# A change to a kernel

A Trainium2 kernel in Tile for eight cores. Each change is traced through the code before it is run; then its result is given, and at the end why.

## The inputs

From the reference program:

~~~python
D_MODEL = 1024
BATCH = 1
SEQ = 512
DEPTH = 2
HEAD_DIM = 64
N_SLOTS = 8
DILATED_GROUPS = ((128, 1), (512, 4), (2048, 16))
N_GROUPS = len(DILATED_GROUPS)
HALF_SPAN = 64
BLK = 64
ATT_WIDTH = N_SLOTS * HEAD_DIM
QKV_WIDTH = N_GROUPS * 3 * ATT_WIDTH
ALIBI_MAX = 8.0
POOL_WINDOWS = (2, 4, 8, 16)
POOL_GROUP = 128
POOL_WIDTH = len(POOL_WINDOWS) * POOL_GROUP
IN_WIDTH = QKV_WIDTH + POOL_WIDTH + 2 * D_MODEL
D_FF = -(-8 * D_MODEL // (3 * 256)) * 256
ALPHA = (2 * DEPTH) ** 0.25
BETA = (8 * DEPTH) ** -0.25
LN_EPS = 1e-5
N_MOD = 6
kernel_name = "hybrid_dilated_attn_pool_deepnorm_adaln"
_drawn_inputs = setup_float32
def setup_float32(seed: int = 0) -> dict:
    key = jax.random.key(0)
    ks = jax.random.split(key, 20)
    f32 = jnp.float32
    nrm = lambda k, shape, s: jax.random.normal(k, shape, f32) * s
    L = DEPTH
    return {
        "x": nrm(ks[0], (BATCH, SEQ, D_MODEL), 1.0),
        "c": nrm(ks[1], (BATCH, D_MODEL), 1.0),
        "w_ada": nrm(ks[2], (L, D_MODEL, N_MOD * D_MODEL), 0.2 * D_MODEL ** -0.5),
        "b_ada": nrm(ks[3], (L, N_MOD * D_MODEL), 0.01),
        "w_in": nrm(ks[4], (L, D_MODEL, IN_WIDTH), D_MODEL ** -0.5),
        "w_pool_mix": nrm(ks[5], (L, len(POOL_WINDOWS), POOL_GROUP, POOL_GROUP), POOL_GROUP ** -0.5),
        "pool_scale": 1.0 + nrm(ks[6], (L, POOL_WIDTH), 0.1),
        "w_att_out": nrm(ks[7], (L, ATT_WIDTH, D_MODEL), ATT_WIDTH ** -0.5),
        "w_pool_out": nrm(ks[8], (L, POOL_WIDTH, D_MODEL), POOL_WIDTH ** -0.5),
        "w_o": nrm(ks[9], (L, D_MODEL, D_MODEL), BETA * D_MODEL ** -0.5),
        "ln1_g": 1.0 + nrm(ks[10], (L, D_MODEL), 0.05),
        "ln1_b": nrm(ks[11], (L, D_MODEL), 0.02),
        "w_ffn_in": nrm(ks[12], (L, D_MODEL, 2 * D_FF), D_MODEL ** -0.5),
        "w_ffn_out": nrm(ks[13], (L, D_FF, D_MODEL), BETA * D_FF ** -0.5),
        "ln2_g": 1.0 + nrm(ks[14], (L, D_MODEL), 0.05),
        "ln2_b": nrm(ks[15], (L, D_MODEL), 0.02),
    }
def setup_float32(seed=0):
    import zlib
    import numpy as np
    out = dict(_drawn_inputs(seed))
    spreads = {}
    factors = {'b_ada': 6.908}
    for name, (base, spread) in spreads.items():
        noise = np.random.default_rng([zlib.crc32(name.encode()), seed]).standard_normal(out[name].shape)
        drawn = base * np.exp(spread * noise) if base else spread * noise
        out[name] = __import__('jax').numpy.asarray(drawn.astype(out[name].dtype))
    for name, factor in factors.items():
        out[name] = (out[name] * factor).astype(out[name].dtype)
    return out
def setup_inputs():
    return {k: jnp.asarray(v).astype(jnp.bfloat16) for k, v in setup_float32(0).items()}
~~~

## The kernel

This version passes the check below. Parts that the changes do not touch are left out, as marked.

~~~python
# ... lines 1 to 4 stand in the diff
import concourse.tile as tile
from concourse import mybir
BF = mybir.dt.bfloat16
F32 = mybir.dt.float32
ALU = mybir.AluOpType
AF = mybir.ActivationFunctionType
AX = mybir.AxisListType
ET = mybir.EngineType
GROUPS = [list(range(8))]
L = 2
D = 1024
# ... lines 16 to 19 left out
SET_EXP = "exp_and_others"
SET_LN = "natural_log_exp_and_others"
# ... lines 22 to 30 left out
def _tables():
    l1 = np.arange(128)
# ... lines 33 to 35 left out
    for ph in range(4):
# ... lines 37 to 44 left out
        for i, (a, pk) in enumerate(nat):
# ... lines 46 to 74 left out
def kernel(tc, ins, outs):
# ... lines 76 to 82 left out
    eye_d = nc.inline_tensor(eye_np, name="eye")
    pid = nc.sync.partition_id()
    V, A, G, T = nc.vector, nc.scalar, nc.gpsimd, nc.tensor
    with contextlib.ExitStack() as stack:
        stack.enter_context(tc.manual_schedule())
        cst = stack.enter_context(tc.sbuf_pool(name="cst", bufs=1))
        wts = stack.enter_context(tc.sbuf_pool(name="wts", bufs=2))
        act = stack.enter_context(tc.sbuf_pool(name="act", bufs=1))
        rot = stack.enter_context(tc.sbuf_pool(name="rot", bufs=2))
        psp = stack.enter_context(tc.psum_pool(name="psp", bufs=8))
        def ps(name, shape=(128, 512), dt=F32):
            return psp.tile(list(shape), dt, name=name, tag="ps")
        rows = cst.tile([128, 2, 128], BF, name="rows")
        V.memset(rows[:], 0.0)
# ... lines 97 to 112 stand in the diff
        w_in, wap, wpo, mix, w_o, w_fi, w_fo = [], [], [], [], [], [], []
        def w_in_view(l):
            v = ins["w_in"][l].rearrange("(k p) n -> p k n", p=128)
            return v, v[:, :, 0:4608].rearrange("p k (g j n) -> p k g j n", g=3, j=3)
        QK = ((0, 0, 0), (64, 1, 0), (128, 0, 1), (192, 1, 1), (256, 2, 0), (320, 2, 1))
        def load_qk(l, which):
            v, qkv = w_in_view(l)
            if len(w_in) == l:
                w_in.append(wts.tile([128, 8, 896], BF, name=f"w_in{l}", tag="w_in"))
            t = w_in[l]
            for lo, g, j in which:
                nc.sync.dma_start(out=t[:, :, lo : lo + 64], in_=qkv[:, :, g, j, bass.ds(pid * 64, 64)])
        def load_v(l):
            v, qkv = w_in_view(l)
            t = w_in[l]
            nc.sync.dma_start(out=t[:, :, 384:448], in_=qkv[:, :, 0, 2, bass.ds(pid * 64, 64)])
            nc.sync.dma_start(out=t[:, :, 448:512], in_=v[:, :, bass.ds(pid * 64 + 4608, 64)])
            for lo, g in ((512, 1), (576, 2)):
                nc.sync.dma_start(out=t[:, :, lo : lo + 64], in_=qkv[:, :, g, 2, bass.ds(pid * 64, 64)])
        def load_gates(l):
            v, qkv = w_in_view(l)
            t = w_in[l]
            for a in range(2):
                for i in range(2):
                    nc.sync.dma_start(
                        out=t[:, 4 * i : 4 * i + 4, 640 + a * 128 : 768 + a * 128],
                        in_=v[:, 4 * i : 4 * i + 4, bass.ds(pid * 128 + (5120 + 1024 * a), 128)],
                    )
        def load_mid(l):
            t = wts.tile([128, 8, 128], BF, name=f"wap{l}", tag="wap")
            nc.sync.dma_start(out=t[0:64, :, :], in_=ins["w_att_out"][l].rearrange("(r p) n -> p r n", p=64)[:, :, bass.ds(pid * 128, 128)])
            wap.append(t)
            t = wts.tile([128, 4, 128], BF, name=f"wpo{l}", tag="wpo")
            nc.sync.dma_start(out=t[:], in_=ins["w_pool_out"][l].rearrange("(g p) n -> p g n", p=128)[:, :, bass.ds(pid * 128, 128)])
            wpo.append(t)
            t = wts.tile([128, 4, 128], BF, name=f"mix{l}", tag="mix")
            nc.sync.dma_start(out=t[:], in_=ins["w_pool_mix"][l].rearrange("g c d -> c g d"))
            mix.append(t)
            t = wts.tile([128, D], BF, name=f"w_o{l}", tag="w_o")
            nc.sync.dma_start(out=t[:], in_=ins["w_o"][l])
            w_o.append(t)
        def load_ffn(l):
# ... lines 155 to 165 left out
            w_fo.append(t)
        ngate = [0]
        def dma_gate(src):
            t = cst.tile([1, 16], src.dtype, name=f"gate{ngate[0]}")
            ngate[0] += 1
            nc.sync.dma_start(out=t[:], in_=src)
        load_qk(0, QK[0:3])
# ... lines 173 to 178 stand in the diff
        V.memset(mean_w[:], 1.0 / D)
        mean_f = cst.tile([128, 128], F32, name="mean_f")
        V.memset(mean_f[:], 1.0 / D)
        mvs = []
        for h in range(2):
            t = cst.tile([128, 32], BF, name=f"mv{h}")
# ... lines 185 to 188 left out
        G.memset(wcol[:], 0.0)
        qk01 = [act.tile([128, 640], BF, name=f"{n}01") for n in ("q", "k")]
        qk2 = [act.tile([128, 512], BF, name=f"{n}2") for n in ("q", "k")]
        for t in qk01:
            V.memset(t[:, 0:16], 0.0)
            V.memset(t[:, 528:544], 0.0)
# ... lines 195 to 212 stand in the diff
            for j in range(8 * n):
                T.matmul(p[:, j : j + 1], ada[l][:, (8 * lo + j) * 128 : (8 * lo + j + 1) * 128], scb[:], start=True, stop=True)
            mine = cst.tile([128, 8 * n], F32, name=f"pmm{l}{lo}")
            V.tensor_copy(mine[:], p[:, 0 : 8 * n])
            return mine
        def mod_gather(l, lo, n, mine):
            every = cst.tile([128, 8, 8 * n], F32, name=f"pme{l}{lo}")
            with tc.collective(replica_groups=GROUPS, shared_outs=[every[:]], sems=1) as cc:
                inc = cc.remote_dma_broadcast_einops(every[:], mine[:], remote_sem=cc.sems[0], repeat="R p f -> S p R f")
                cc.wait_inc(cc.sems[0], inc, acquire=[every[:]])
            return every
        def mod_finish(l, lo, n, every):
            tot = cst.tile([128, 8 * n], F32, name=f"pmt{l}{lo}")
            V.tensor_reduce(out=tot[:], in_=every[:].rearrange("p r f -> p f r"), axis=AX.X, op=ALU.add)
            for m in range(lo, lo + n):
                one = 1.0 if m in (1, 2, 4, 5) else 0.0
                V.scalar_tensor_tensor(
# ... lines 230 to 235 stand in the diff
                self.cm = tc.collective(replica_groups=GROUPS, shared_outs=[t[:] for t in dsts], sems=2)
                self.cc = self.cm.__enter__()
            def go(self, h, src, **pattern):
                d = self.dsts[h][:]
                inc = self.cc.remote_dma_broadcast_einops(d, src, remote_sem=self.cc.sems[h], **pattern)
# ... lines 241 to 256 left out
        class Prep:
            def __init__(self, name, i, g, b, s1=None, s0=None):
                self.i, self.double = i, s1 is not None
                if self.double:
                    gs = cst.tile([128, 8], F32, name=f"gs{i}")
# ... lines 262 to 267 stand in the diff
                    ag = cst.tile([128, 8], F32, name=f"ag{i}")
                    V.tensor_scalar(out=ag[:], in0=g, scalar1=ALPHA, scalar2=None, op0=ALU.mult)
# ... lines 270 to 276 stand in the diff
        class Boundary:
            def __init__(self, name, h, prep):
                self.name, self.h, self.p = name, h, prep
            def sums(self, xres, rcv):
                yps = ps(f"y_{self.name}", (128, 8, 32))
                T.matmul(yps[:], eye[:], xres[:], start=True, stop=False, **kw)
                for r in range(8):
                    T.matmul(yps[:], eye[:], rcv[:, r, :].rearrange("p (m t) -> p m t", m=8), start=False, stop=r == 7, **kw)
                y = self.y = rot.tile([128, 8, 2, 32], BF, name="ysq")
                A.activation(out=y[:, :, 0, :], in_=yps[:], func=AF.Copy)
                V.tensor_tensor(out=y[:, :, 1, :], in0=y[:, :, 0, :], in1=y[:, :, 0, :], op=ALU.mult)
                self.yg = rot.tile([128, 8, 32], BF, name="yg")
# ... lines 289 to 340 stand in the diff
            def bc(self, t):
                return t[:].unsqueeze(1).to_broadcast([128, 8, 32])
            def output(self, out_view=None):
                q = ps(f"q_{self.name}", (128, 8, 32))
                for k in range(8):
                    T.matmul(q[:, k, :], self.p.rowst[:, k, :], mvs[self.h][:], start=True, stop=True)
                if not self.p.double:
# ... lines 348 to 356 left out
            def residual(self):
                mb = self.small("mb", BF)
                V.tensor_copy(mb[:], self.ms[:])
                cen = rot.tile([128, 8, 32], BF, name="cen")
                V.tensor_tensor(out=cen[:], in0=self.y[:, :, 0, :], in1=self.bc(mb), op=ALU.subtract)
                V.tensor_tensor(out=cen[:], in0=cen[:], in1=self.bc(self.rb), op=ALU.mult)
                V.tensor_tensor(out=cen[:], in0=cen[:], in1=self.p.ag[:], op=ALU.mult)
                x = rot.tile([128, 8, 32], BF, name=f"xres{self.h}")
                V.tensor_tensor(out=x[:], in0=cen[:], in1=self.p.ab[:], op=ALU.add)
                return x
# ... lines 367 to 370 left out
        def h_tiles(name):
            return [act.tile([128, 8, 256], BF, name=f"hT{h}_{name}", tag=f"hT{h}") for h in range(2)]
        tx = ps("tx", (128, 8, 64), BF)
        for k in range(8):
            T.transpose(tx[:, k, :], xin[:, k * 128 : (k + 1) * 128], eye[0:64, 0:64])
# ... lines 376 to 381 stand in the diff
            T.matmul(est[:], mean_w[:], ey[:, k, :, :], start=k == 0, stop=k == 7)
        pmm = mod_partial(0, 0, 2)
# ... lines 384 to 389 stand in the diff
        V.scalar_tensor_tensor(out=ev[:], in0=est[:, 1, :], scalar=EPS, in1=emsq[:], op0=ALU.add, op1=ALU.subtract)
        A.activation(out=er[:], in_=ev[:], func=AF.Ln)
        A.activation(out=erb[:], in_=er[:], func=AF.Exp, scale=-0.5)
        A.preload_act_table_set(SET_EXP)
        ez = act.tile([128, 8, 64], BF, name="ez")
        V.tensor_tensor(out=ez[:], in0=ey[:, :, 0, :], in1=est[:, 0, :].unsqueeze(1).to_broadcast([128, 8, 64]), op=ALU.subtract)
        V.tensor_tensor(out=ez[:], in0=ez[:], in1=erb[:].unsqueeze(1).to_broadcast([128, 8, 64]), op=ALU.mult)
        mod_finish(0, 0, 2, every)
        hT = h_tiles("l0")
        ex = Exchange(hT)
        xres = []
        for h in range(2):
            t = slice(32 * h, 32 * h + 32)
            w = rot.tile([128, 8, 32], BF, name="w")
            V.tensor_tensor(out=w[:], in0=ez[:, :, t], in1=mod[:, 0, 1, :].unsqueeze(2).to_broadcast([128, 8, 32]), op=ALU.mult)
            hh = rot.tile([128, 8, 32], BF, name="hown")
            V.tensor_tensor(out=hh[:], in0=w[:], in1=mod[:, 0, 0, :].unsqueeze(2).to_broadcast([128, 8, 32]), op=ALU.add)
            ex.go(h, flat(hh), **GATHER)
        ex.close()
        for h in range(2):
            x = rot.tile([128, 8, 32], BF, name=f"xres{h}")
# ... lines 411 to 426 stand in the diff
        colB = cst.tile([128, 128], F32, name="colB")
        V.tensor_copy(colB[:], tB[:])
        lnv = colB[:, 0:64].rearrange("p (i l k) -> p i l k", i=4, l=2)
        bnds = [(lnv[:, 0, 0, :], lnv[:, 1, 0, :]), (lnv[:, 2, 0, :], lnv[:, 3, 0, :]), (lnv[:, 0, 1, :], lnv[:, 1, 1, :])]
        prod = cst.tile([128, 3, 5, 8], F32, name="prod")
        for i, (g, b) in enumerate(bnds):
            V.tensor_copy(prod[:, i, 0, :], g)
            V.tensor_copy(prod[:, i, 1, :], b)
            for j, (x0, x1) in enumerate(((g, g), (g, b), (b, b))):
# ... lines 436 to 445 stand in the diff
            s = cst.tile([128, 4, 8, 128], BF, name=f"stat{i}", tag="stat", bufs=2)
            for j in range(4):
                G.tensor_copy(s[:, j, :, :], stat_cols[i][:, j, :].unsqueeze(2).to_broadcast([128, 8, 128]))
            stat.append(s)
        def make_cols(i):
            g, b = bnds[i]
# ... lines 452 to 461 left out
            V.tensor_scalar(out=cols[:, 2, :], in0=prod[:, i, 2, :], scalar1=h2[:], scalar2=sc2, op0=ALU.subtract, op1=ALU.mult)
            gb = cst.tile([128, 8], F32, name=f"gb{i}")
            V.tensor_scalar(out=gb[:], in0=prod[:, i, 3, :], scalar1=K(3), scalar2=sc2, op0=ALU.subtract, op1=ALU.mult)
            gk = cst.tile([128, 8], F32, name=f"gk{i}")
# ... lines 466 to 495 stand in the diff
                self.kc = act.tile([64, 8, 4, 16], BF, name=f"kc{l}", tag="kc")
                self.vT0 = act.tile([128, 8, 4, 16], BF, name=f"vT0{l}", tag="vT0")
                self.vT1 = act.tile([128, 4, 8, 16], BF, name=f"vT1{l}", tag="vT1")
# ... lines 499 to 501 left out
            def inproj(self, h, b):
# ... lines 503 to 507 left out
                pv = p[:].rearrange("p (r e j) -> p r e j", r=8, e=2)
                phase = lambda t: t.rearrange("p (e r j) -> p r e j", e=2, r=8)
                f2 = slice(2 * h, 2 * h + 2)
                if b == 0:
                    A.activation(out=phase(qk01[0][:, 16 + 256 * h : 272 + 256 * h]), in_=pv, func=AF.Copy)
                elif b == 1:
                    V.tensor_copy(phase(qk01[1][:, 16 + 256 * h : 272 + 256 * h]), pv)
                    A.activation(out=self.kc[:, :, f2, :], in_=pv[0:64], func=AF.Copy)
                elif b == 2:
                    A.activation(out=phase(qk2[0][64:128, 256 * h : 256 * h + 256]), in_=pv[0:64], func=AF.Copy)
                    V.tensor_copy(phase(qk2[1][64:128, 256 * h : 256 * h + 256]), pv[64:128])
# ... lines 519 to 538 stand in the diff
                            q01[0:64, n0 + 32 * s : n0 + 32 * s + 32],
                            k01[0:64, 32 * s : 32 * s + 512].rearrange("d (p w) -> d p w", p=4)[:, :, 0:64],
                            start=True, stop=True,
# ... lines 542 to 562 stand in the diff
            def scores(self, half):
                l = self.l
                q01, k01 = qk01
                q2, k2 = qk2
                pA, pB = ps(f"tA{l}{half}"), ps(f"tB{l}{half}")
                phs = (2 * half, 2 * half + 1)
# ... lines 569 to 586 left out
                for i, ph in enumerate(phs):
                    n0, m0 = 16 + 128 * ph, 128 * ph
# ... lines 589 to 620 left out
            def pooling(self):
# ... lines 622 to 635 left out
            def values(self, half):
# ... lines 637 to 639 left out
                first = set()
# ... lines 641 to 644 left out
                for g in (1, 2):
                    for dst in (po, pz):
                        for i in range(2):
                            ph = 2 * half + i
# ... lines 649 to 664 left out
            def pool_weights(self):
                l = self.l
                pmx = ps(f"pmx{l}", (128, 4, 128), BF)
                for g in range(4):
                    T.transpose(pmx[:, g, :], mix[l][:, g, :], eye[:])
                mixs = rot.tile([128, 4, 128], BF, name="mixs", bufs=1)
                V.tensor_tensor(
                    out=mixs[:], in0=pmx[:], in1=colB[:, 64 + 4 * l : 68 + 4 * l].unsqueeze(2).to_broadcast([128, 4, 128]), op=ALU.mult
                )
                self.mixs = mixs
# ... lines 675 to 700 left out
        def partial(name, terms, part, lo=0, hi=4):
            for i in range(lo, hi):
# ... lines 703 to 707 left out
                dst = part[:, :, 2 * i : 2 * i + 2, :].rearrange("p s m t -> p m s t")
                src = p[:].rearrange("p (m s t) -> p m s t", m=2, s=8)
                if i % 2 == 0:
                    A.activation(out=dst, in_=src, func=AF.Copy)
                else:
                    V.tensor_copy(dst, src)
        def part_tiles(name):
            return [act.tile([128, 8, 8, 32], BF, name=f"{name}{h}", tag=f"part{h}") for h in range(2)]
        def rcv_tiles(name):
# ... lines 717 to 723 stand in the diff
            for a in range(2):
                p = ps(f"f{l}{h}{i}{a}", (128, 256))
                for k in range(8):
                    T.matmul(p[0:n, :], w_fi[l][:, k, a, 128 * i : 128 * i + n], hv[:, :, k, :], start=k == 0, stop=k == 7)
                pp.append(p)
                if a == 0:
                    t = rot.tile([128, 256], BF, name="ft")
# ... lines 731 to 738 stand in the diff
        def ffn_terms(l, hid):
            def term(i):
# ... lines 741 to 874 stand in the diff
                pend = bds[1]
        fall = [wts.tile([32, 8, D], BF, name=f"fall{h}", tag=("w_in", "w_fi")[h], bufs=(2, 1)[h]) for h in range(2)]
        ov = out[0].rearrange("(r j f) d -> j f r d", r=8, f=4)
        ex = Exchange(fall)
        def finish(h, o):
            to = ps(f"to{h}", (32, D), BF)
            for k in range(8):
                T.transpose(to[:, 128 * k : 128 * k + 128], o[:, k, :], eye[:])
            fin = act.tile([32, D], BF, name=f"fin{h}", tag=f"hT{h}")
            A.activation(out=fin[:], in_=to[:], func=AF.Copy)
# ... lines 885 to 891 stand in the diff
        finish(1, bds[1].output())
        ex.close()
~~~

## The check

Each version is built for the chip and then run in the instruction-level simulator with its race detector on. The run must end, and the outputs must be finite and agree with the reference within bounds. A version can fail by a data race, a semaphore race, a deadlock, NaN or inf, wrong values, a read of memory that it has not written, or a refusal by the build. The simulator fills memory that was never written with NaN and refuses most reads of bytes that still belong to an earlier tile. Tile gives a tile its slot at its first write; tiles of one tag take their slots in the order in which the code first writes them, while other ready work may be reordered; a deadlock over slots is found when the kernel is built.

## Change 1, to the kernel above

~~~diff
--- before.py
+++ after.py
@@ -1,4 +1,5 @@
 import contextlib
+import itertools
 import numpy as np
 import ml_dtypes
 import concourse.bass as bass
@@ -97,16 +98,17 @@
         A.preload_act_table_set(SET_EXP)
         eye = cst.tile([128, 128], BF, name="eye")
         A.dma_start(out=eye[:], in_=eye_d[:, :])
-        nc.sync.dma_start(out=rows[0:1, 0, :], in_=ins["c"][:, :])
         xin = act.tile([64, D], BF, name="xin")
         A.dma_start(out=xin[:], in_=ins["x"][0])
-        nc.sync.dma_start(out=rows[32:128, 0, :], in_=ins["b_ada"].rearrange("l (m p) -> (l m) p", p=128))
         def load_ada(l, ms):
             t = ada[l]
             for m in ms:
                 nc.sync.dma_start(out=t[:, m * D : (m + 1) * D], in_=ins["w_ada"][l][:, m * D : (m + 1) * D])
         ada = [wts.tile([128, 6 * D], BF, name=f"ada{l}", tag="ada", bufs=1) for l in range(1)]
+        ccol = cst.tile([128, 1], BF, name="ccol")
+        nc.sync.dma_start(out=ccol[:], in_=ins["c"].rearrange("o p -> p o"))
         load_ada(0, (0, 1))
+        nc.sync.dma_start(out=rows[32:128, 0, :], in_=ins["b_ada"].rearrange("l (m p) -> (l m) p", p=128))
         for i, nm in enumerate(("ln1_g", "ln1_b", "ln2_g", "ln2_b")):
             G.dma_start(out=rows[i * 16 : i * 16 + 16, 1, :], in_=ins[nm].rearrange("l (k p) -> (l k) p", p=128))
         G.dma_start(out=rows[64:72, 1, :], in_=ins["pool_scale"].rearrange("l (g p) -> (l g) p", p=128))
@@ -173,6 +175,9 @@
         tsd = act.tile([128, 1280], BF, name="tsd", tag="apR0")
         ttd = act.tile([128, 512], BF, name="ttd", tag="apR1")
         slp = cst.tile([128, 3], F32, name="slp")
+        warm_src = cst.tile([128, 512], BF, name="warm_src")
+        G.memset(warm_src[:], 0.0)
+        uid = itertools.count()
         ones = cst.tile([128, 128], BF, name="ones")
         V.memset(ones[:], 1.0)
         mean_w = cst.tile([128, 128], BF, name="mean_w")
@@ -195,18 +200,14 @@
         dms = [act.tile([128, 160], BF, name=f"dm{i}") for i in range(4)]
         for t in dms:
             G.memset(t[:], 0.0)
-        tA = ps("tA", (128, 128), BF)
-        T.transpose(tA[:], rows[:, 0, :], eye[:])
-        colA = cst.tile([128, 128], F32, name="colA")
-        V.tensor_copy(colA[:], tA[:])
-        bada = colA[:, 32:128].rearrange("p (l m k) -> p l m k", l=2, m=6)
         th = cst.tile([128, 1], F32, name="th")
-        A.activation(out=th[:], in_=colA[:, 0:1], func=AF.Tanh, scale=0.5)
+        A.activation(out=th[:], in_=ccol[:], func=AF.Tanh, scale=0.5)
         sc = cst.tile([128, 1], F32, name="sc")
-        V.scalar_tensor_tensor(out=sc[:], in0=th[:], scalar=1.0, in1=colA[:, 0:1], op0=ALU.add, op1=ALU.mult)
+        V.scalar_tensor_tensor(out=sc[:], in0=th[:], scalar=1.0, in1=ccol[:], op0=ALU.add, op1=ALU.mult)
         scb = cst.tile([128, 1], BF, name="scb")
         V.tensor_scalar(out=scb[:], in0=sc[:], scalar1=0.5, scalar2=None, op0=ALU.mult)
-        A.preload_act_table_set(SET_LN)
+        colA = cst.tile([128, 128], F32, name="colA")
+        bada = colA[:, 32:128].rearrange("p (l m k) -> p l m k", l=2, m=6)
         mod = cst.tile([128, L, 6, 8], F32, name="mod")
         def mod_partial(l, lo, n):
             p = ps(f"pm{l}{lo}")
@@ -230,6 +231,10 @@
                     out=mod[:, l, m, :], in0=tot[:, (m - lo) * 8 : (m - lo) * 8 + 8], scalar=one, in1=bada[:, l, m, :], op0=ALU.add, op1=ALU.add
                 )
         kw = dict(skip_group_check=True)
+        def warm(n):
+            p = ps(f"warm{next(uid)}")
+            for _ in range(n):
+                T.matmul(p[:], eye[:], warm_src[:], start=True, stop=True)
         class Exchange:
             def __init__(self, dsts):
                 self.dsts = dsts
@@ -262,6 +267,8 @@
                     V.tensor_tensor(out=gs[:], in0=g, in1=s1, op=ALU.mult)
                     bs = cst.tile([128, 8], F32, name=f"bs{i}")
                     V.tensor_tensor(out=bs[:], in0=b, in1=s1, op=ALU.mult)
+                    V.scalar_tensor_tensor(out=bs[:], in0=s1, scalar=kk[:, i, 1:2], in1=bs[:], op0=ALU.mult, op1=ALU.subtract)
+                    V.tensor_scalar(out=bs[:], in0=bs[:], scalar1=-1.0, scalar2=None, op0=ALU.mult)
                     self.rowst = make_rows(name, [gs[:], bs[:], s1])
                     self.ge = expand(f"ge{name}", gs[:], "ge")
                     self.sh = expand(f"sh{name}", s0, "sh")
@@ -270,7 +277,7 @@
                     ab = cst.tile([128, 8], F32, name=f"ab{i}")
                     V.tensor_scalar(out=ab[:], in0=b, scalar1=ALPHA, scalar2=None, op0=ALU.mult)
                     self.ag, self.ab = expand(f"age{i}", ag[:], "age"), expand(f"abe{i}", ab[:], "abe")
-                    self.stat, self.c4, self.k1 = stat[i], c4[:, i : i + 1], kk[:, i, 1:2]
+                    self.stat, self.c4 = stat[i], c4[:, i : i + 1]
                 else:
                     self.rowst = make_rows(name, [g, b])
                     self.ge = expand(f"ge{name}", g, "ge")
@@ -289,52 +296,48 @@
                 V.tensor_tensor(out=self.yg[:], in0=y[:, :, 0, :], in1=self.p.ge[:], op=ALU.mult)
             def stats(self):
                 st = self.st = ps(f"st_{self.name}", (128, 6, 32))
-                y = self.y
+                y, sw = self.y, self.p.double and self.p.stat
+                first = True
+                for i in range(3 if self.p.double else 0):
+                    for k in range(8):
+                        T.matmul(st[:, 2 + i, :], sw[:, i, k, :], y[:, k, 0, :], start=first, stop=k == 7, **kw)
+                        first = False
                 for k in range(8):
-                    T.matmul(st[:, 0:2, :], mean_w[:], y[:, k, :, :], start=k == 0, stop=k == 7, **kw)
+                    T.matmul(st[:, 0:2, :], mean_w[:], y[:, k, :, :], start=first, stop=k == 7, **kw)
+                    first = False
                 if self.p.double:
-                    sw = self.p.stat
                     for k in range(8):
                         T.matmul(st[:, 5, :], sw[:, 3, k, :], y[:, k, 1, :], start=False, stop=k == 7, **kw)
-                    for i in (2, 0, 1):
-                        for k in range(8):
-                            T.matmul(st[:, 2 + i, :], sw[:, i, k, :], y[:, k, 0, :], start=False, stop=k == 7, **kw)
             def small(self, n, dt=F32):
                 return rot.tile([128, 32], dt, name=n)
             def chain(self):
                 st, mv = self.st, mvs[self.h]
-                ms, msq = self.small("ms"), self.small("msq")
+                ms, msq, v1, l1, r = (self.small(n) for n in ("ms", "msq", "v1", "l1", "r"))
+                rb = self.rb = self.small("rb", BF)
                 A.activation(out=msq[:], in_=st[:, 0, :], func=AF.Square)
                 A.activation(out=ms[:], in_=st[:, 0, :], func=AF.Copy)
-                v1 = self.small("v1")
                 V.scalar_tensor_tensor(out=v1[:], in0=st[:, 1, :], scalar=EPS, in1=msq[:], op0=ALU.add, op1=ALU.subtract)
-                l1 = self.small("l1")
+                if self.p.double:
+                    mp, c2, an, u = (self.small(n) for n in ("mp", "c2", "an", "u1"))
+                    A.activation(out=c2[:], in_=st[:, 2, :], func=AF.Square)
                 A.activation(out=l1[:], in_=v1[:], func=AF.Ln)
-                r = self.small("r")
                 A.activation(out=r[:], in_=l1[:], func=AF.Exp, scale=-0.5)
+                A.activation(out=rb[:], in_=l1[:], func=AF.Exp, scale=-0.5)
                 if self.p.double:
-                    mp, cs, c2, an = (self.small(n) for n in ("mp", "cs", "c2", "an"))
-                    V.tensor_copy(cs[:], st[:, 2, :])
                     V.tensor_tensor(out=mp[:], in0=st[:, 4, :], in1=ms[:], op=ALU.mult)
-                    V.tensor_tensor(out=c2[:], in0=cs[:], in1=cs[:], op=ALU.mult)
                     V.tensor_tensor(out=mp[:], in0=mp[:], in1=c2[:], op=ALU.add)
                     V.tensor_tensor(out=an[:], in0=st[:, 5, :], in1=mp[:], op=ALU.subtract)
-                    u = self.small("u1")
                     V.tensor_tensor(out=u[:], in0=r[:], in1=an[:], op=ALU.mult)
                     V.scalar_tensor_tensor(out=mv[0:1, :], in0=ms[0:1, :], scalar=-1.0, in1=r[0:1, :], op0=ALU.mult, op1=ALU.mult)
                     V.tensor_tensor(out=u[:], in0=st[:, 3, :], in1=u[:], op=ALU.add)
-                    m2 = self.small("m2")
-                    V.tensor_tensor(out=m2[64:65, :], in0=cs[64:65, :], in1=r[64:65, :], op=ALU.mult)
+                    V.scalar_tensor_tensor(out=mv[64:65, :], in0=st[64:65, 2, :], scalar=-1.0, in1=r[64:65, :], op0=ALU.mult, op1=ALU.mult)
                     V.tensor_tensor(out=u[:], in0=u[:], in1=r[:], op=ALU.mult)
-                    V.tensor_scalar(out=mv[64:65, :], in0=m2[64:65, :], scalar1=self.p.k1[64:65, :], scalar2=-1.0, op0=ALU.add, op1=ALU.mult)
                     l2 = self.small("l2")
                     A.activation(out=l2[:], in_=u[:], func=AF.Ln, bias=self.p.c4)
                     self.r2 = self.small("r2", BF)
                     A.activation(out=self.r2[:], in_=l2[:], func=AF.Exp, scale=-0.5)
                 else:
                     V.scalar_tensor_tensor(out=mv[0:1, :], in0=ms[0:1, :], scalar=-1.0, in1=r[0:1, :], op0=ALU.mult, op1=ALU.mult)
-                self.rb = self.small("rb", BF)
-                V.tensor_copy(self.rb[:], r[:])
                 self.ms = ms
                 self.v = rot.tile([128, 8, 32], BF, name="v")
                 V.tensor_tensor(out=self.v[:], in0=self.yg[:], in1=self.bc(self.rb), op=ALU.mult)
@@ -376,6 +379,7 @@
         txv = tx[:].rearrange("p k (j f) -> p k f j", f=4)
         ey = act.tile([128, 8, 2, 64], BF, name="ey")
         A.activation(out=ey[:, :, 0, :].rearrange("p k (f j) -> p k f j", f=4), in_=txv, func=AF.Copy)
+        A.preload_act_table_set(SET_LN)
         V.tensor_tensor(out=ey[:, :, 1, :], in0=ey[:, :, 0, :], in1=ey[:, :, 0, :], op=ALU.mult)
         est = ps("est", (128, 2, 64))
         for k in range(8):
@@ -384,6 +388,10 @@
         dma_gate(pmm[0:1, 0:16])
         load_qk(0, QK[3:6])
         every = mod_gather(0, 0, 2, pmm)
+        tA = ps("tA", (128, 128), BF)
+        T.transpose(tA[:], rows[:, 0, :], eye[:])
+        V.tensor_copy(colA[:], tA[:])
+        warm(10)
         emsq, ev, er = (cst.tile([128, 64], F32, name=n) for n in ("emsq", "ev", "er"))
         erb = cst.tile([128, 64], BF, name="erb")
         A.activation(out=emsq[:], in_=est[:, 0, :], func=AF.Square)
@@ -411,16 +419,36 @@
             V.tensor_scalar(out=x[:], in0=ey[:, :, 0, 32 * h : 32 * h + 32], scalar1=ALPHA, scalar2=None, op0=ALU.mult)
             xres.append(x)
         dma_gate(hh[0:1, 0, 0:16])
-        load_v(0)
-        load_gates(0)
         nc.sync.dma_start(out=slp[:], in_=slopes_d[bass.ds(pid, 1)].rearrange("o p g -> (o p) g"))
         nc.sync.dma_start(out=tsd[:], in_=ts_d[:, :])
         nc.sync.dma_start(out=ttd[:], in_=tt_d[:, :])
+        load_v(0)
+        load_gates(0)
         load_ada(0, (2, 3, 4, 5))
         poolm = cst.tile([128, 400], BF, name="poolm")
         nc.sync.dma_start(out=poolm[:], in_=pool_d[bass.ds(pid // 2, 1)].rearrange("o p g -> (o p) g"))
         load_mid(0)
         load_ffn(0)
+        biasS = cst.tile([128, 1280], BF, name="biasS")
+        biasT = cst.tile([128, 512], BF, name="biasT")
+        def make_bias():
+            for dst, src, n0 in ((biasS, tsd, 1024), (biasT, ttd, 256)):
+                for g, (a, b) in enumerate(((0, n0), (n0, n0 + 128), (n0 + 128, n0 + 256))):
+                    V.tensor_scalar(out=dst[:, a:b], in0=src[:, a:b], scalar1=slp[:, g : g + 1], scalar2=None, op0=ALU.mult)
+        c_eye = eye[:].unsqueeze(1).to_broadcast([128, 8, 128])
+        def gate_diag(l, m, name):
+            gc = cst.tile([128, 8], F32, name=f"gc_{name}")
+            V.tensor_scalar(out=gc[:], in0=mod[:, l, m, :], scalar1=0.5, scalar2=None, op0=ALU.mult)
+            dg = rot.tile([128, 8, 128], BF, name="dg", bufs=1)
+            G.tensor_tensor(out=dg[:], in0=c_eye, in1=gc[:].unsqueeze(2).to_broadcast([128, 8, 128]), op=ALU.mult)
+            return dg
+        def gate_rows(dg, name):
+            gr = rot.tile([128, D], BF, name="gr", bufs=1)
+            for i in range(2):
+                p = ps(f"gr_{name}{i}")
+                T.matmul(p[:], ones[:], dg[:, 4 * i : 4 * i + 4, :].rearrange("p k n -> p (k n)"), start=True, stop=True)
+                A.activation(out=gr[:, 512 * i : 512 * i + 512], in_=p[:], func=AF.Copy)
+            return gr
         vo = [act.tile([128, 4, 128], BF, name=f"vo{g}") for g in range(3)]
         tB = ps("tB", (128, 128), BF)
         T.transpose(tB[:], rows[:, 1, :], eye[:])
@@ -436,10 +464,7 @@
                 V.tensor_tensor(out=prod[:, i, 2 + j, :], in0=x0, in1=x1, op=ALU.mult)
         psum5 = cst.tile([128, 15], F32, name="psum5")
         V.tensor_reduce(out=psum5[:], in_=prod[:].rearrange("p i j k -> p (i j) k"), axis=AX.X, op=ALU.add)
-        pk = ps("pk")
-        T.matmul(pk[:, 0:15], mean_f[:], psum5[:], start=True, stop=True)
         kk = cst.tile([128, 3, 5], F32, name="kk")
-        V.tensor_copy(kk[:].rearrange("p i j -> p (i j)"), pk[:, 0:15])
         c4 = cst.tile([128, 3], F32, name="c4")
         stat, stat_cols = [], []
         def make_stat(i):
@@ -466,30 +491,14 @@
             V.tensor_scalar(out=gk[:], in0=cols[:, 0, :], scalar1=K(1), scalar2=2.0, op0=ALU.mult, op1=ALU.mult)
             V.tensor_tensor(out=cols[:, 1, :], in0=gb[:], in1=gk[:], op=ALU.subtract)
             stat_cols.append(cols)
-        for i in range(3):
-            make_cols(i)
-        make_stat(0)
-        make_stat(1)
-        biasS = cst.tile([128, 1280], BF, name="biasS")
-        biasT = cst.tile([128, 512], BF, name="biasT")
-        def make_bias():
-            for dst, src, n0 in ((biasS, tsd, 1024), (biasT, ttd, 256)):
-                for g, (a, b) in enumerate(((0, n0), (n0, n0 + 128), (n0 + 128, n0 + 256))):
-                    V.tensor_scalar(out=dst[:, a:b], in0=src[:, a:b], scalar1=slp[:, g : g + 1], scalar2=None, op0=ALU.mult)
-        c_eye = eye[:].unsqueeze(1).to_broadcast([128, 8, 128])
-        def gate_diag(l, m, name):
-            gc = cst.tile([128, 8], F32, name=f"gc_{name}")
-            V.tensor_scalar(out=gc[:], in0=mod[:, l, m, :], scalar1=0.5, scalar2=None, op0=ALU.mult)
-            dg = rot.tile([128, 8, 128], BF, name="dg", bufs=1)
-            G.tensor_tensor(out=dg[:], in0=c_eye, in1=gc[:].unsqueeze(2).to_broadcast([128, 8, 128]), op=ALU.mult)
-            return dg
-        def gate_rows(dg, name):
-            gr = rot.tile([128, D], BF, name="gr", bufs=1)
-            for i in range(2):
-                p = ps(f"gr_{name}{i}")
-                T.matmul(p[:], ones[:], dg[:, 4 * i : 4 * i + 4, :].rearrange("p k n -> p (k n)"), start=True, stop=True)
-                A.activation(out=gr[:, 512 * i : 512 * i + 512], in_=p[:], func=AF.Copy)
-            return gr
+        def ln_consts():
+            pk = ps("pk")
+            T.matmul(pk[:, 0:15], mean_f[:], psum5[:], start=True, stop=True)
+            V.tensor_copy(kk[:].rearrange("p i j -> p (i j)"), pk[:, 0:15])
+            for i in range(3):
+                make_cols(i)
+            make_stat(0)
+            make_stat(1)
         class Layer:
             def __init__(self, l):
                 self.l = l
@@ -519,20 +528,32 @@
                 elif b == 3:
                     A.activation(out=self.vT0[:, :, f2, :], in_=pv, func=AF.Copy)
                 elif b == 4:
-                    V.tensor_copy(self.vT1[:, f2, :, :].rearrange("p e r j -> p r e j"), pv)
+                    A.activation(out=self.vT1[:, f2, :, :].rearrange("p e r j -> p r e j"), in_=pv, func=AF.Copy)
                 else:
                     A.activation(out=self.gts[:, b - 5, 256 * h : 256 * h + 256], in_=p[:], func=AF.Tanh, scale=0.5)
-            def maxima(self, half):
-                l = self.l
+            def maxima_b(self, half):
                 q01, k01 = qk01
                 q2, k2 = qk2
                 if half == 0:
                     self.mx = rot.tile([128, 4], F32, name="mx")
-                mx = self.mx
-                pA, pB = ps(f"sA{l}{half}"), ps(f"sB{l}{half}")
+                pB = ps(f"sB{self.l}{half}")
+                for i in range(2):
+                    n0, m0 = 16 + 128 * (2 * half + i), 128 * (2 * half + i)
+                    T.matmul(pB[:, 256 * i : 256 * i + 128], q01[64:128, n0 : n0 + 128], k01[64:128, n0 : n0 + 128], start=True, stop=True)
+                    T.matmul(pB[:, 256 * i + 128 : 256 * i + 256], q2[64:128, m0 : m0 + 128], k2[64:128, m0 : m0 + 128], start=True, stop=True)
                 for i in range(2):
                     ph = 2 * half + i
-                    n0 = 16 + 128 * ph
+                    junk = rot.tile([128, 256], BF, name="junk")
+                    V.tensor_tensor_reduce(
+                        out=junk[:], in0=pB[:, 256 * i : 256 * i + 256], in1=biasS[:, 1024:1280], scale=1.0,
+                        scalar=-3e38, op0=ALU.add, op1=ALU.max, accum_out=self.mx[:, ph : ph + 1],
+                    )
+            def maxima_a(self, half):
+                q01, k01 = qk01
+                mx = self.mx
+                pA = ps(f"sA{self.l}{half}")
+                for i in range(2):
+                    n0 = 16 + 128 * (2 * half + i)
                     for s in range(4):
                         T.matmul(
                             pA[32 * s : 32 * s + 32, 256 * i : 256 * i + 256],
@@ -542,21 +563,13 @@
                         )
                 for i in range(2):
                     ph = 2 * half + i
-                    n0 = 16 + 128 * ph
-                    m0 = 128 * ph
-                    T.matmul(pB[:, 256 * i : 256 * i + 128], q01[64:128, n0 : n0 + 128], k01[64:128, n0 : n0 + 128], start=True, stop=True)
-                    T.matmul(pB[:, 256 * i + 128 : 256 * i + 256], q2[64:128, m0 : m0 + 128], k2[64:128, m0 : m0 + 128], start=True, stop=True)
+                    junk = rot.tile([128, 256], BF, name="junk")
+                    V.tensor_tensor_reduce(
+                        out=junk[:], in0=pA[:, 256 * i : 256 * i + 256], in1=biasS[:, 256 * ph : 256 * ph + 256], scale=1.0,
+                        scalar=mx[:, ph : ph + 1], op0=ALU.add, op1=ALU.max, accum_out=mx[:, ph : ph + 1],
+                    )
                 for i in range(2):
                     ph = 2 * half + i
-                    junk = rot.tile([128, 512], BF, name="junk", bufs=1)
-                    V.tensor_tensor_reduce(
-                        out=junk[:, 0:256], in0=pA[:, 256 * i : 256 * i + 256], in1=biasS[:, 256 * ph : 256 * ph + 256], scale=1.0,
-                        scalar=-3e38, op0=ALU.add, op1=ALU.max, accum_out=mx[:, ph : ph + 1],
-                    )
-                    V.tensor_tensor_reduce(
-                        out=junk[:, 256:512], in0=pB[:, 256 * i : 256 * i + 256], in1=biasS[:, 1024:1280], scale=1.0,
-                        scalar=mx[:, ph : ph + 1], op0=ALU.add, op1=ALU.max, accum_out=mx[:, ph : ph + 1],
-                    )
                     V.tensor_scalar(
                         out=dms[ph][:, 16:144], in0=eye[:], scalar1=mx[:, ph : ph + 1], scalar2=-1.0, op0=ALU.mult, op1=ALU.mult
                     )
@@ -717,7 +730,7 @@
             return [act.tile([128, 8, 256], BF, name=f"{name}{h}", tag=f"rcv{h}") for h in range(2)]
         def flat4(t):
             return t[:].rearrange("p s m t -> p (s m t)")
-        def ffn_tile(l, h, i, hid, part=None):
+        def ffn_tile(l, h, i, hid, between=None):
             n = 96 if i == 2 else 128
             hv = hT[h][:].rearrange("p r (k t) -> p r k t", k=8)
             pp = []
@@ -731,8 +744,8 @@
                     A.activation(out=t[0:n, :], in_=p[0:n, :], func=AF.Tanh, scale=0.5)
                     uu = rot.tile([128, 256], BF, name="fu")
                     V.scalar_tensor_tensor(out=uu[0:n, :], in0=t[0:n, :], scalar=1.0, in1=p[0:n, :], op0=ALU.add, op1=ALU.mult)
-                    if part is not None:
-                        part()
+                    if between is not None:
+                        between()
             hd = act.tile([128, 256], BF, name=f"hid{l}{h}{i}", tag=f"hid{h}{i}")
             V.tensor_tensor(out=hd[0:n, :], in0=uu[0:n, :], in1=pp[1][0:n, :], op=ALU.mult)
             hid.append(hd)
@@ -741,134 +754,154 @@
                 n = 96 if i == 2 else 128
                 return (lambda m: w_fo[l][0:n, i, 128 * m : 128 * m + 128]), hid[i][0:n, :]
             return [term(i) for i in range(3)]
+        def loads(*fns):
+            for f in fns:
+                f()
         pend = None
         for l in range(L):
             lay = Layer(l)
-            for b in (0, 1):
-                lay.inproj(0, b)
-            if pend is not None:
+            if l == 0:
+                for h, b in ((0, 0), (0, 1), (0, 2)):
+                    lay.inproj(h, b)
+                ln_consts()
+                make_bias()
+                lay.maxima_b(0)
+                for h, b in ((1, 1), (1, 2), (1, 0)):
+                    lay.inproj(h, b)
+                fill = [(0, 3), (1, 3), (0, 4), (1, 4), (0, 5), (1, 5), (0, 6), (1, 6)]
+            else:
+                lay.inproj(0, 0)
+                lay.inproj(0, 1)
                 pend.sums(xres_old[1], rcv2[1])
-            lay.inproj(0, 2)
-            if pend is not None:
+                lay.inproj(0, 2)
                 pend.stats()
                 pend.chain()
-            lay.inproj(0, 3)
-            lay.inproj(0, 4)
-            if pend is not None:
+                lay.inproj(0, 3)
+                lay.inproj(0, 4)
                 hh = pend.output()
                 ex.go(1, flat(hh), **GATHER)
                 ex.close()
                 xres.append(pend.residual())
-                dma_gate(hh[0:1, 0, 0:16])
+                dma_gate(hT[1][0:1, 0, 0:16])
                 load_ffn(1)
                 make_stat(2)
-            A.preload_act_table_set(SET_EXP)
-            lay.inproj(0, 5)
-            lay.inproj(0, 6)
-            if l == 0:
-                make_bias()
-            for b in (1, 2, 0):
-                lay.inproj(1, b)
+                lay.maxima_b(0)
+                A.preload_act_table_set(SET_EXP)
+                lay.inproj(0, 5)
+                lay.inproj(0, 6)
+                for b in (1, 2, 0):
+                    lay.inproj(1, b)
+                fill = [(1, 3), (1, 4), (1, 5), (1, 6)]
+            nf = len(fill) // 4
+            filler = lambda: [lay.inproj(*fill.pop(0)) for _ in range(nf)]
+            lay.maxima_a(0)
+            lay.maxima_b(1)
+            filler()
+            lay.maxima_a(1)
+            filler()
+            lay.transposes()
+            lay.scores(0)
+            lay.pooling()
             if l == 0:
                 pmm = mod_partial(0, 2, 4)
                 every = mod_gather(0, 2, 4, pmm)
-            lay.maxima(0)
-            lay.inproj(1, 3)
-            lay.maxima(1)
-            lay.inproj(1, 4)
-            lay.transposes()
-            if l == 0:
+                ada.append(wts.tile([128, 6 * D], BF, name="ada1", tag="ada", bufs=1))
+                load_ada(1, range(3))
                 mod_finish(0, 2, 4, every)
             dg = gate_diag(l, 2, f"1{l}")
-            lay.scores(0)
-            lay.pooling()
-            lay.inproj(1, 5)
+            filler()
             lay.values(0)
             apR = [act.tile([128, 8, 256], BF, name=f"apR{l}{h}", tag=f"apR{h}") for h in range(2)]
             ex = Exchange(apR)
             ex.go(0, lay.ap[:, 0].rearrange("p r e j -> p (r e j)"), **GATHER)
             lay.scores(1)
-            lay.inproj(1, 6)
+            lay.pool_weights()
+            gr = gate_rows(dg, f"1{l}")
+            filler()
             A.preload_act_table_set(SET_LN)
-            lay.pool_weights()
             lay.values(1)
             ex.go(1, lay.ap[:, 1].rearrange("p r e j -> p (r e j)"), **GATHER)
             ex.close()
             lay.pool_weights2()
-            gr = gate_rows(dg, f"1{l}")
             V.tensor_tensor(out=w_o[l][:], in0=w_o[l][:], in1=gr[:], op=ALU.mult)
+            prep = Prep(f"1{l}", 2 * l, *bnds[2 * l], mod[:, l, 4, :], mod[:, l, 3, :])
+            dg = gate_diag(l, 5, f"2{l}")
             wo_term = lambda m: w_o[l][:, 128 * m : 128 * m + 128]
             parts, rcv = part_tiles(f"pa{l}"), rcv_tiles(f"ra{l}")
             ex = Exchange(rcv)
             mg = lay.project(0, apR[0])
             partial(f"wo{l}0", [(wo_term, mg[:])], parts[0])
             ex.go(0, flat4(parts[0]), **SCATTER)
+            if l == 0:
+                dma_gate(apR[1][0:1, 0, 0:16])
+                load_ada(1, range(3, 6))
             mg = lay.project(1, apR[1])
+            bds = [Boundary(f"1{l}{h}", h, prep) for h in range(2)]
+            bds[0].sums(xres[0], rcv[0])
             partial(f"wo{l}1", [(wo_term, mg[:])], parts[1])
             ex.go(1, flat4(parts[1]), **SCATTER)
             ex.close()
-            prep = Prep(f"1{l}", 2 * l, *bnds[2 * l], mod[:, l, 4, :], mod[:, l, 3, :])
-            dg = gate_diag(l, 5, f"2{l}")
-            bds = [Boundary(f"1{l}{h}", h, prep) for h in range(2)]
-            bds[0].sums(xres[0], rcv[0])
             bds[0].stats()
             bds[0].chain()
             hT = h_tiles(f"f{l}")
             hh = bds[0].output()
             ex = Exchange(hT)
             ex.go(0, flat(hh), **GATHER)
+            gr = gate_rows(dg, f"2{l}")
             bds[1].sums(xres[1], rcv[1])
             bds[1].stats()
             bds[1].chain()
+            if l == 0:
+                dma_gate(rcv[1][0:1, 0, 0:16])
+                load_qk(1, QK[0:3])
+                dma_gate(hT[0][0:1, 0, 0:16])
+                load_qk(1, QK[3:6])
+                load_v(1)
+                pmm = mod_partial(1, 0, 6)
+            hid = [[], []]
+            ffn_tile(l, 0, 0, hid[0])
             hh = bds[1].output()
             ex.go(1, flat(hh), **GATHER)
             ex.close()
             A.preload_act_table_set(SET_EXP)
-            xres = [b.residual() for b in bds]
             if l == 0:
-                dma_gate(hh[0:1, 0, 0:16])
-                ada.append(wts.tile([128, 6 * D], BF, name="ada1", tag="ada", bufs=1))
-                load_ada(1, range(6))
-                load_qk(1, QK)
-                load_v(1)
+                dma_gate(hT[1][0:1, 0, 0:16])
                 load_gates(1)
                 load_mid(1)
-            hid = [[], []]
-            ffn_tile(l, 0, 0, hid[0])
-            gr = gate_rows(dg, f"2{l}")
+                every = mod_gather(1, 0, 6, pmm)
+            ffn_tile(l, 0, 1, hid[0])
             for i in range(3):
                 n = 96 if i == 2 else 128
                 V.tensor_tensor(out=w_fo[l][0:n, i, :], in0=w_fo[l][0:n, i, :], in1=gr[0:n, :], op=ALU.mult)
-            ffn_tile(l, 0, 1, hid[0])
             ffn_tile(l, 0, 2, hid[0])
-            if l == 0:
-                pmm = mod_partial(1, 0, 6)
-                every = mod_gather(1, 0, 6, pmm)
+            xres = [b.residual() for b in bds]
             ffn_tile(l, 1, 0, hid[1])
             parts, rcv2 = part_tiles(f"pf{l}"), rcv_tiles(f"rf{l}")
             ex = Exchange(rcv2)
             partial(f"fo{l}0", ffn_terms(l, hid[0]), parts[0])
             ex.go(0, flat4(parts[0]), **SCATTER)
-            ffn_tile(l, 1, 1, hid[1])
             if l == 0:
                 mod_finish(1, 0, 6, every)
                 prep = Prep("20", 1, *bnds[1], mod[:, 1, 1, :], mod[:, 1, 0, :])
             else:
                 prep = Prep("21", 3, lnv[:, 2, 1, :], lnv[:, 3, 1, :])
             bds = [Boundary(f"2{l}{h}", h, prep) for h in range(2)]
-            ffn_tile(l, 1, 2, hid[1])
+            ffn_tile(l, 1, 1, hid[1])
+            ffn_tile(l, 1, 2, hid[1], lambda: bds[0].sums(xres[0], rcv2[0]))
             A.preload_act_table_set(SET_LN)
-            bds[0].sums(xres[0], rcv2[0])
-            partial(f"fo{l}1", ffn_terms(l, hid[1]), parts[1], 0, 2)
             bds[0].stats()
             bds[0].chain()
+            partial(f"fo{l}1", ffn_terms(l, hid[1]), parts[1], 0, 2)
+            if l == 0:
+                hT = h_tiles("l1")
+                hh = bds[0].output()
+            else:
+                fin_o = bds[0].output()
             partial(f"fo{l}1", ffn_terms(l, hid[1]), parts[1], 2, 4)
             ex.go(1, flat4(parts[1]), **SCATTER)
             ex.close()
             xres_old = xres
             if l == 0:
-                hT = h_tiles("l1")
-                hh = bds[0].output()
                 ex = Exchange(hT)
                 ex.go(0, flat(hh), **GATHER)
                 xres = [bds[0].residual()]
@@ -885,7 +918,7 @@
             ex.go(h, fin[:], **GATHER)
             for e, eng in enumerate((nc.sync, nc.scalar)):
                 eng.dma_start(out=ov[:, 2 * h + e], in_=fall[h][16 * e : 16 * e + 16])
-        finish(0, bds[0].output())
+        finish(0, fin_o)
         bds[1].sums(xres_old[1], rcv2[1])
         bds[1].stats()
         bds[1].chain()
~~~

### Trace

1. Hunks in order.
 - `itertools` import. `c` now goes to `ccol` [128,1]; the `rows[32:128]` load moves after `load_ada(0, (0, 1))`.
 - New `warm_src` and `uid`. The `tA`/`colA` work moves to after the first `mod_gather`. `warm(n)` takes a "ps" slot.
 - `Prep` folds k1 into `bs`. `stats` reorders its matmuls in the `st` bank. `chain` drops `cs` and `m2` and writes `rb` from Exp.
 - The SET_LN preload moves. DMA loads are reordered. `pk`, `make_cols` and `make_stat` become `ln_consts`.
 - `maxima` splits into `maxima_b` and `maxima_a`; `junk` shrinks to [128,256]. `ffn_tile` gains `between`.
 - The main loop is reordered, with new gates on `apR[1]`, `rcv[1]`, `hT[0]` and `hT[1]`. The tail uses `fin_o`.

2. `ccol`. Does `ins["c"].rearrange("o p -> p o")` give 128 rows? The old line filled `rows[0:1, 0, :]`, which is [1,128], from `ins["c"][:, :]`, so this core's `c` is [1,128] and the view is [128,1]. Shapes match. It is 128 runs of 2 bytes: slow but far below the 65,535-descriptor limit that the Trainium skill's DMA page gives. The last DRAM dim has count 1, so its step reaches no second element. The readers, Tanh and `scalar_tensor_tensor`, follow the DMA.

3. `colA`. Its view `bada` is made before any write. Who writes before the first read? `V.tensor_copy(colA[:], tA[:])` stands before `mod_finish(0, 0, 2, every)`, the first reader in the code. The `tA` transpose reads `rows[:, 0, :]`: `V.memset(rows[:], 0.0)` filled partitions 0..31, and the `b_ada` DMA fills 32..127. Column 0 of `colA` is now zero, and its only printed readers moved to `ccol`. Written before read.

4. `warm(10)`. Ten matmuls with N=512 fp32 fill exactly one 2 KiB bank. `eye` and `warm_src` are written earlier, by DMA and `G.memset`. Each has start=True, so each overwrites. The tile has no reader and its slot frees after the last matmul. Among the 8 slots only `est` and one or two small tiles are live then.

5. `stats`. Does the order break accumulation? For a double prep the first matmul is i=0, k=0 into `st[:, 2, :]` with start=True. The Trainium skill's PSUM page says this clears the bits of the whole bank in the written quadrants. k=1..7 then add. `st[:, 3, :]`, `st[:, 4, :]`, `st[:, 0:2, :]` and `st[:, 5, :]` each begin on clear bits and overwrite, then add. No second start occurs. For "21", range(0) leaves `first` True, so k=0 of the mean starts. `self.y, self.p.double and self.p.stat` parses as a pair. Row numbers are as before. Sums are right.

6. The k1 algebra. Before, row 64 was -(c·r + k1), multiplying s1. Now `bs` = s1·k1 − b·s1, then negated: b·s1 − k1·s1. Row 64 is −st[2]·r. The output sum, with the old `bs` row's factor of one, is the same. `mvs` row 32 lies in omitted lines, but the old bias row needed the same constant. `kk` is written in `ln_consts` before the first `Prep`, and i is 0, 1, 2 within [128,3,5]. Each Vector operation in `chain` has one PSUM input at most: `st[64:65, 2, :]` with `r[64:65]` in SBUF.

7. `maxima_b(0)` runs in layer 0 after inproj (0,0), (0,1), (0,2). It reads columns 16..271 of `q01`/`k01` and 0..255 of `q2`/`k2`; h=0 writes exactly those. `maxima_a` with s=3 reads `k01[0:64, 96:608]` in blocks, to column 543; h=1 writes up to 527 and the memset 528..543. (1,1) precedes it in both layers. `mx` columns 0,1 are seeded with -3e38 by b, then used as scalar by a; `maxima_b(1)` fills 2,3 before `maxima_a(1)`. `biasS` is made first, and `make_bias` reads `tsd` before `apR` takes that tag.

8. The fill list. Layer 0 has 8 items, nf=2, four calls: items 3,3 / 4,4 / 5,5 / 6,6. Layer 1 has 4 items, nf=1. Two calls precede `transposes()`, so `vT0` and `vT1` are whole. Are gates read early? `gts` holds 128 columns of the D-wide gates while `values` yields 64-wide heads; the consumer stands in omitted lines, and `project` comes after all four calls.

9. Activation sets. `ffn_tile(l, 0, 0, hid[0])` issues Tanh before the SET_EXP preload, while SET_LN was last preloaded. Would Tanh read a wrong table? The Trainium skill warns that a missing function gives garbage, yet says a compiler pass loads a set before every activation that needs one. `bds[1].chain()`, the last Ln user, precedes it on the in-order engine, so a switch costs time only.

10. Reads before `close`. `bds[0].sums(xres[0], rcv[0])`, `ffn_tile(l, 0, 0, ...)` and `dma_gate(hT[0]...)` follow `go(0)` while the exchange is open. The wait stands in omitted lines of `Exchange`. The printed old loop reads `hT[0]` by `inproj(0, ...)` and `rcv2[0]` by `sums` between `go(0)` and `close`, so the per-half data is acquired by then; the new reads hold the same half. `rcv[1]`, `apR[1]` and `hT[1]` gates come after close.

11. `ada1`, bufs=1. Its first write waits for `mod_partial(0, 2, 4)`, printed just above. Sync then issues pieces 0..2, the `apR[1]` gate, and 3..5, before `mod_partial(1, 0, 6)`. No sync entry ahead of them needs that matmul. No cycle. `mod_gather(1, 0, 6, pmm)` runs with no exchange open.

12. Rotating tiles. Is an old residual input lost by the deferred `residual()`? `ysq`, `ms` and `rb` have two slots, used by `bds[0]` and `bds[1]`. The next `sums` is in `ffn_tile(l, 1, 2, ...)`, after both residuals. Prep "20" follows them too, so `age`/`abe` survive; Prep "11" follows `pend.residual()`. `dg` and `gr` with one slot: the "1{l}" rows are read by `w_o` before "2{l}" rows are written. `make_stat(2)` follows `pend.stats()`, and stat0 was last read in layer 0.

13. The tail. `fin_o` is made only at l=1, and `finish(0, fin_o)` comes before the next `output()`. Layer 0's `hh` is sent by the new exchange after the old one closes. `warm_src` adds 1 KiB of SBUF and the new gates a little; `junk` keeps 1 KiB.

14. Weighing. No step reached a failure. The riskiest new access is the read of `rcv[0]` and `hT[0]` in an open exchange, covered by the per-half acquire that the old reads before `ex.close()` imply. Some doubt stays over the omitted lines and the Tanh table. The forecast is that it passes.

Verdict before the run: it passes the check (chance of passing: 82 in 100).

### Result

The version passed the check.

## Why change 1 passed

A near version read memory that it had not written, or went out of bounds:

~~~text
concourse.bass_interp.WorkerFailure: Worker process crashed during simulation: 1 (exit code 1), 2 (exit code 1), 3 (exit code 1), 4 (exit code 1), 5 (exit code 1), 6 (exit code 1), 7 (exit code 1), 8 (exit code 1)
Worker 1 raised RuntimeError: Attempt to read data for sbuf tensor hT1_f0_1062 (id: 157) accessed memory that's potentially conflicting with
- hT1_l0_261 (line 375, id: 46)
(The other workers' errors are in this exception's `raised`, and on stderr.)
~~~

From that version to this one:

~~~diff
--- before.py
+++ after.py
@@ -858,7 +858,4 @@
                 load_qk(1, QK[3:6])
                 load_v(1)
-                dma_gate(hT[1][0:1, 0, 0:16])
-                load_gates(1)
-                load_mid(1)
                 pmm = mod_partial(1, 0, 6)
             hid = [[], []]
@@ -869,4 +866,7 @@
             A.preload_act_table_set(SET_EXP)
             if l == 0:
+                dma_gate(hT[1][0:1, 0, 0:16])
+                load_gates(1)
+                load_mid(1)
                 every = mod_gather(1, 0, 6, pmm)
             ffn_tile(l, 0, 1, hid[0])
~~~

The place most easily broken is the gate on the new `hT[1]`. `hT = h_tiles(f"f{l}")` gives the names new tiles under tags `hT0` and `hT1`. The pool `act` has bufs=1, so `hT1_f0` shares its one slot with `hT1_l0` and takes it only at its first write. Its data are written by `ex.go(1, flat(hh), **GATHER)`.

In this version `dma_gate(hT[1][0:1, 0, 0:16])` stands after that `go` and after `ex.close()`. The read therefore finds a tile that has been written, and the exchange's wait can order it; the wait itself is in left-out lines.

The near version placed the gate before `pmm = mod_partial(1, 0, 6)`, ahead of `ex.go(1, ...)`. All eight workers crashed, and only worker 1's error is printed. That message names a read of `hT1_f0_1062` conflicting with `hT1_l0_261`: the bytes still belonged to the earlier tile. The message does not name the reading instruction; it is the gate by elimination, since the three moved lines are the only difference, only the gate among them reads `hT[1]`, and every other read of that tile stands unchanged in the version that passed.

The deciding rule, refusal of reads of bytes that still belong to an earlier tile, comes from the check's statement and the message. The gate on `hT[0]` stays earlier safely, because `ex.go(0, flat(hh), **GATHER)` precedes it.

The trace in hindsight. The forecast was right. The deciding words are in step 10: "`rcv[1]`, `apR[1]` and `hT[1]` gates come after close". That is the position the near version lacked, though the step gave it one clause and did not say that the bytes of the shared slot of `hT1` belong to the earlier tile until `ex.go(1, ...)` writes them. One point of step 1 is false: `ffn_tile` does not gain `between`, since the diff only renames its argument `part`; nothing turns on it.

Steps resting on left-out lines: 6 (row 32 of `mvs`), 8 (the consumer of `gts`), 10 (the wait inside `Exchange`) and 12 (the slots of `age` and `abe`, in `expand`). Step 9 relied on table loads being placed by the compiler. The pass settles for the simulator the doubts over the open exchange and the Tanh; it settles nothing about the chip's tables.

To carry over. When a gate or other early read is moved and its name has just been rebound to a fresh tile in a one-slot tag, check that the write of that same half stands before the read in the code.
